# A change to a kernel

A Trainium2 kernel in Tile for eight cores. Each change is traced through the code before it is run; then its result is given, and at the end why.

## The inputs

From the reference program:

~~~python
D_MODEL = 2048
BATCH = 1
SEQ = 256
DEPTH = 1
PLE_DIM = 256
MIX_WIDTH = D_MODEL
HG_KEY = 128
HG_VAL = 128
HG_WIDTH = MIX_WIDTH // 2
HG_HEADS = HG_WIDTH // HG_KEY
ATT_HEAD_DIM = 128
ATT_WIDTH = MIX_WIDTH - HG_WIDTH
ATT_HEADS = ATT_WIDTH // ATT_HEAD_DIM
DILATED_BRANCHES = ((128, 1), (512, 4), (2048, 16))
ATT_BLOCK = 128
CHUNK = 64
D_FF = 5632
CONV_WIDTH = 3
EPS = 1e-6
IN_SIZES = (HG_WIDTH, HG_WIDTH, HG_WIDTH, HG_WIDTH, ATT_WIDTH, ATT_WIDTH, ATT_WIDTH)
IN_COLS = sum(IN_SIZES)
MEM_LEN = 256
HEAD_DIM = 128
N_CONV_GROUPS = 4
CONV_W = N_CONV_GROUPS * HEAD_DIM
CONV_K = 31
N_FOX_HEADS = 8
FOX_W = N_FOX_HEADS * HEAD_DIM
N_MEM_HEADS = 4
MEM_W = N_MEM_HEADS * HEAD_DIM
MIX_W = CONV_W + FOX_W + MEM_W
Q_BLOCK = 128
FORGET_BIAS_INIT = 2.0
D_IN = 3 * CONV_W + 4 * FOX_W + N_FOX_HEADS + 2 * MEM_W
_drawn_inputs = setup_float32
def setup_float32(seed=0):
    out = dict(first_inputs(seed))
    for name, value in second_inputs(seed + 1).items():
        if name != "x":
            out[name + "_2"] = value
    return out
def setup_float32(seed=0):
    import zlib
    import numpy as np
    out = dict(_drawn_inputs(seed))
    spreads = {}
    factors = {'conv_b': 3.489,
     'mem_2': 3.391,
     'norm_g_2': 4.972,
     'mem_norm_g_2': 8.0,
     'b_f_2': 64.0,
     'conv_b_2': 39.043,
     'conv_ln_g_2': 42.152,
     'conv_ln_b_2': 171.871,
     'w_mem_kv_2': 3.228}
    for name, (base, spread) in spreads.items():
        noise = np.random.default_rng([zlib.crc32(name.encode()), seed]).standard_normal(out[name].shape)
        drawn = base * np.exp(spread * noise) if base else spread * noise
        out[name] = __import__('jax').numpy.asarray(drawn.astype(out[name].dtype))
    for name, factor in factors.items():
        out[name] = (out[name] * factor).astype(out[name].dtype)
    return out
def setup_inputs():
    return {k: jnp.asarray(v).astype(jnp.bfloat16) for k, v in setup_float32(0).items()}
~~~

## The kernel

This version passes the check below. Parts that the changes do not touch are left out, as marked.

~~~python
import contextlib
import numpy as np
import ml_dtypes
import concourse.bass as bass
from concourse import mybir
F = mybir.ActivationFunctionType
ALU = mybir.AluOpType
AX = mybir.AxisListType
ET = mybir.EngineType
BF, F16, F32, U16 = mybir.dt.bfloat16, mybir.dt.float16, mybir.dt.float32, mybir.dt.uint16
EPS = 1e-6
NEG = -1e30
SCALE = 128 ** -0.5
def input_shard_spec():
    c = ("core_a", "core_b", "hbm")
    last2, last3 = (None, c), (None, None, c)
    return {
# ... lines 18 to 20 left out
        "mem_2": last3, "w_down": (None, c, None), "w_mem_kv_2": (None, c, None),
# ... lines 22 to 44 left out
def kernel(tc, ins, outs):
    nc = tc.nc
    V, A, P, T, S = nc.vector, nc.scalar, nc.gpsimd, nc.tensor, nc.sync
    GROUP = [list(range(8))]
# ... lines 49 to 51 left out
    HV = [slice(0, 128), slice(128, 256)]
    SYNC = mybir.DependencyInfo(mybir.DependencyClass.Sync, mybir.DependencyReason.DATA)
    with tc.sbuf_pool(name="w", bufs=1) as wp, tc.sbuf_pool(name="wz", bufs=1) as wz, \
            tc.sbuf_pool(name="wu", bufs=1) as wu, tc.sbuf_pool(name="wd", bufs=1) as wd, tc.sbuf_pool(name="wf", bufs=1) as wf, tc.sbuf_pool(name="wo", bufs=1) as wo, tc.sbuf_pool(name="a", bufs=1) as ap0, \
            tc.psum_pool(name="ps", bufs=8) as ps, contextlib.ExitStack() as stk:
        order = tc.manual_schedule(engines={ET.SP, ET.PE, ET.Pool})
        order.__enter__()
        ap = ap0
        cnt = [0]
        def sb(shape, dt=F16, tag=None, pool=None):
            pool = ap if pool is None else pool
            cnt[0] += 1
            nm = tag or f"t{cnt[0]}"
            return pool.tile(shape, dt, name=nm, tag=nm)
# ... lines 66 to 75 left out
        zb = reuse(wz, 28672)
        eb = reuse(wu, 45056)
        db = reuse(wd, 24576)
        fb = reuse(wf, 13312)
# ... lines 80 to 82 left out
        ob0 = reuse(wo, 8192)
# ... lines 84 to 93 left out
        def bank(dt=F32, n=512):
            return ps.tile([128, n], dt, name="b", tag="b")
        def load(out, in_, after=None):
            d = S.dma_start(out=out, in_=in_)
            if after is not None:
                tc.add_manual_dep(d.ins, after.ins.name, SYNC, reason="bulk load behind an exchange")
            return d
        def rows(src, n, pool=None, after=None):
            t = (pool or sb)([128, n], BF)
            load(t[:], src.rearrange("(o n) -> o n", o=1).to_broadcast([128, n]), after)
            return t
        xb = [eb([128, 2048], BF) for h in range(2)]
        eye32 = sb([128, 128], F32)
        pr1 = db([32, 128], BF)
        load(eye32[:], nc.inline_tensor(eye_c, name="eye_c")[:, :])
        load(xb[0][:], ins["x"][0, HV[0], :])
        load(pr1[:16], ins["ln_mix_pre"][0, :].rearrange("(a b) -> a b", b=128))
        load(pr1[16:], ins["ln_ffn_pre"][0, :].rearrange("(a b) -> a b", b=128))
        load(xb[1][:], ins["x"][0, HV[1], :])
        prm = db([64, 128], BF)
        pl = []
        def pload(out, in_):
            pl.append((out, in_))
        V.memset(prm[:], 0.0)
        cw, cb = ins["conv_w"][0], ins["conv_b"]
# ... lines 119 to 127 left out
        cflat = ins["conv_w_2"][0].rearrange("k c -> (k c)")
        pload(prm[44:59, :], cflat[:1920].rearrange("(m x) -> m x", x=128))
        pload(prm[59:60, :64], cflat[1920:].rearrange("(m x) -> m x", x=64))
        pload(prm[60:62, :], ins["ln_ffn_post"][0, :].rearrange("(a b) -> a b", b=128))
        pload(prm[62:64, :], ins["norm_g_2"][0, :].rearrange("(a b) -> a b", b=128))
        w_in = wz.tile([128, 16, 896], BF, name="w_in", tag="w_in", offset=0)
        wv = ins["w_in"][0].rearrange("(k p) c -> p k c", p=128)
        for k in range(0, 16, 2):
            load(w_in[:, k:k + 2], wv[:, k:k + 2])
            if k >= 4:
                for _ in range(3):
                    if pl:
                        load(*pl.pop(0))
        kbf = sb([128, 7 * 128], BF)
        load(kbf[:], nc.inline_tensor(bias_c, name="bias_c")[:, :])
        k16 = db([128, 8 * 128], F16)
        load(k16[:], nc.inline_tensor(masks_c, name="masks_c")[:, :])
        hgn = rows(ins["hgrn_norm"][0, :], 128, db)
        memb = fb0([128, 2, 256], BF)
        load(memb[:], ins["mem_2"][0].rearrange("(h p) c -> p h c", p=128))
        memg = rows(ins["mem_norm_g_2"][0, :], 256, db)
        wkv = sb([128, 2, 1024], BF, pool=wp)
        load(wkv[:], ins["w_mem_kv_2"][0].rearrange("(k p) c -> p k c", p=128))
        w_out = wo.tile([128, 16, 256], BF, name="w_out", tag="w_out", offset=0)
        load(w_out[:], ins["w_out"][0].rearrange("(k p) c -> p k c", p=128))
        xo = db([128, 2, 256], BF)
        load(xo[:], ins["x"][0, :, ds(pid * 256, 256)].rearrange("(h p) c -> p h c", p=128))
        wpost = rows(ins["ln_mix_post"][0, :], 256, db)
        wfpre = rows(ins["ln_ffn_pre"][0, ds(pid * 256, 256)], 256, db)
        w_pg = sb([128, 16, 256], BF, pool=wp)
        pgv = ins["w_pg"][0].rearrange("(k p) c -> p k c", p=128)
        def load_pg(k, after):
            load(w_pg[:, 4 * k:4 * k + 4], pgv[:, 4 * k:4 * k + 4], after)
        load_pg(0, None)
        load_pg(1, None)
        a2s = eb([128, 8, 256])
        a2r = db([128, 8, 256])
        mkr = sb([128, 2, 8, 194], tag="mkr")
# ... lines 166 to 170 left out
        st1s = [db([128, 1], F32) for _ in range(2)]
        st1 = [db([128, 8], F32) for _ in range(2)]
        st2s = [db([128, 1], F32) for _ in range(2)]
        st2 = [sb([128, 8], F32) for _ in range(2)]
        e2s = [db([128, 256]), sb([128, 256])]
        e2 = [sb([128, 8, 256], tag=f"e2{h}") for h in range(2)]
        junk2 = sb([128, 256], BF)
        eyeb = sb([128, 128], BF)
        eyep = sb([128, 384])
        eye16 = eyep[:, 128:256]
        oneb = sb([128, 1], BF)
        nhalf = sb([128, 1], F32)
        MQ = db([128, 7, 256])
# ... lines 184 to 189 stand in the diff
            inc = cc.remote_dma_broadcast_einops(dst, src, remote_sem=cc.sems[i], **kw)
            return cc.wait_inc(cc.sems[i], inc, acquire=[dst])
        def power(m, w=1):
            r = sb([128, w], F32)
            P.tensor_tensor(r[:], m, nhalf[:, :1].to_broadcast([128, w]), ALU.pow)
            return r
        def rstd(sums, n, w=1):
            m = sb([128, w], F32)
            V.tensor_scalar(m[:], sums, 1.0 / n, EPS, ALU.mult, ALU.add)
            return power(m[:], w)
        def rstd8(st, n=2048.0):
            m = sb([128, 1], F32)
            t = sb([128, 8], F32, tag="rs8")
            V.tensor_scalar(t[:], st, 1.0 / n, EPS, ALU.mult, ALU.add, accum_out=m[:])
            return power(m[:])
        def warm(n):
            b = bank()
            for i in range(n):
                T.matmul(b[:, :128], wk[:], wk[:], start=True, stop=True)
        def spread(r):
            b = bank()
            T.matmul(b[:, :128], r[:, 0:1].to_broadcast([128, 128]), eye32[:], start=True, stop=True)
            t = sb([128, 128], F32)
            A.activation(t[:], b[:, :128], F.Copy)
# ... lines 214 to 216 left out
        P.memset(nhalf[:], -0.5)
        P.memset(oneb[:], 1.0)
        P.memset(eyep[:, :128], 0.0)
        P.memset(eyep[:, 256:], 0.0)
        cc = tc.collective(replica_groups=GROUP, sems=13, shared_outs=[t[:] for t in ea_ + st1 + st2 + e2] + [a2r[:], mkr[:]])
        with cc as cc:
# ... lines 223 to 228 stand in the diff
            V.tensor_copy(eyeb[:], eye32[:])
            V.tensor_copy(eye16, eye32[:])
            lnm = db([128, 32], F32)
            xT = eb([128, 16, 256])
            junk = eb([128, 2048], BF)
            R1 = db([128, 256], F32)
            rr = []
# ... lines 236 to 246 left out
            def evac(hh, j, a, e):
                V.tensor_tensor(xT[:, 8 * j + a:8 * j + e, HV[hh]], xps[hh, j][:, a * 128:e * 128].rearrange("p (k t) -> p k t", t=128),
                                lnm[:, 8 * j + a:8 * j + e].unsqueeze(2).to_broadcast([128, e - a, 128]), ALU.mult)
# ... lines 250 to 253 left out
            for k in range(8):
                A.activation(xT[:, 8 + k, HV[1]], xps[1, 1][:, k * 128:k * 128 + 128], F.Copy, scale=lnm[:, 8 + k:9 + k])
            for hh in range(2):
                ss = sb([128, 1], F32)
                A.activation(junk[:], xb[hh][:], F.Square, accum_out=ss[:])
                rr.append(rstd(ss[:], 2048.0))
# ... lines 260 to 265 left out
            V.tensor_tensor(memn[:], memb[:], memg[:].unsqueeze(1).to_broadcast([128, 2, 256]), ALU.mult)
            msq = sb([128, 2], F32)
            for m in range(2):
                A.activation(junk2[:, :256], memb[:, m], F.Square, accum_out=msq[:, m:m + 1])
            memT = fb0([128, 2, 256])
            for u in range(7):
# ... lines 272 to 281 stand in the diff
                    for m in range(2):
                        for a in range(2):
                            T.transpose(b[:, a * 256 + m * 128:a * 256 + m * 128 + 128], memn[:, m, a * 128:a * 128 + 128], eye16)
                    A.activation(memT[:], b[:, :512].rearrange("p (a m) -> p a m", a=2), F.Copy)
            wpp = db([128, 256], F32)
            P.tensor_tensor(wpp[:], wpost[:], wfpre[:], ALU.mult)
            xw = db([128, 256], F32)
            P.tensor_tensor(xw[:], xo[:, 0], wfpre[:], ALU.mult)
            send(cc, 0, a2r[:], a2s[:], "R P S F -> S P R F")
            def seg(s):
                return a2r[:, ds((pid + 8 * s) // 7, 1), :].rearrange("p o t -> p (o t)")
            w_up = wu.tile([128, 16, 1024], BF, name="w_up", tag="w_up", offset=0)
            w_up2 = wu.tile([128, 16, 384], BF, name="w_up2", tag="w_up2", offset=32768)
            uv = ins["w_up"][0].rearrange("(k p) c -> p k c", p=128)
            UC = [(0, 384), (384, 704), (704, 1024), (1024, 1408)]
            def load_up(i, k, after):
                a, e = UC[i]
                o = a if a < 704 else a + 5632 - 704
                dst = w_up[:, 4 * k:4 * k + 4, a:e] if i < 3 else w_up2[:, 4 * k:4 * k + 4]
                return load(dst, uv[:, 4 * k:4 * k + 4, ds(pid * 704 + o, e - a)], after)
            for k in range(4):
                load_up(0, k, lastu)
            for k in range(2):
                load_up(1, k, lastu)
            w_pe = sb([128, 2, 256], BF, pool=wp)
            load(w_pe[:], ins["w_pe"][0].rearrange("(k p) c -> p k c", p=128), lastu)
            pb = sb([128, 2, 256], BF)
            load(pb[:], ins["p"][0, 0].rearrange("(h p) c -> p h c", p=128), lastu)
            mks = fb0([128, 2, 8, 194])
            for m in range(2):
                for n in range(2):
                    b = bank()
                    for a in range(2):
                        T.matmul(b[:], memT[:, a, m * 128:m * 128 + 128], wkv[:, a, n * 512:n * 512 + 512], start=a == 0, stop=a == 1)
                    if n == 0:
                        V.tensor_copy(mks[:, m, :, :128].rearrange("p (h e) c -> p h e c", e=2),
                                      b[:].rearrange("p (h o c) -> p h o c", h=4, o=1).to_broadcast([128, 4, 2, 128]))
# ... lines 319 to 358 stand in the diff
            for hh in range(2):
                nk = 128 * (hh + 1)
                b = bank()
                base = 0 if hh == 0 else 256
                T.matmul(b[:, :nk], eyeb[:], kbf[:, base:base + nk], start=True, stop=False)
# ... lines 364 to 393 stand in the diff
                T.matmul(b[:, 256:384], wm[:, :128], eyeb[:], start=True, stop=False)
                for i in range(2):
                    T.matmul(b[64 * i:64 * i + 32, 288 + 64 * i:320 + 64 * i], Kb[:, 5, o + 64 * i:o + 64 * i + 32],
# ... lines 397 to 404 stand in the diff
                    T.matmul(b[:, :128], sms[hh][:, j], tm[:, hh, 0], start=j == 0, stop=hh == 0 and j == 6)
                if hh == 1:
# ... lines 407 to 413 stand in the diff
            def rec_send(hh, oh):
                b = bank(F16, 1024)
# ... lines 416 to 428 stand in the diff
                ev = A.activation(eat_s[hh][:], b[:, :128], F.Copy)
# ... lines 430 to 444 stand in the diff
                for c in range(8):
                    T.matmul(wb[hh][:, :256], (erc, eat)[j][hh][:, c], w_out[:, 8 * j + c], start=j == 1 and c == 0, stop=j == 0 and c == 7)
            zb2 = reuse(wz, 28672)
# ... lines 448 to 455 stand in the diff
                else:
                    V.tensor_tensor(mw[:, hh], wb[hh][:, :256], wpost[:], ALU.mult)
            def st2_send(hh):
                ev = A.activation(junk2[:, :256], hr[hh][:], F.Square, accum_out=st2s[hh][:])
                send(cc, 9 + hh, st2[hh][:], st2s[hh][:])
                return ev
            def tsend(cc, i, hw, dst, src):
                b = bank(F16, 1024)
                for a in range(2):
                    T.transpose(b[:, a * 128:a * 128 + 128], hw[:, a * 128:a * 128 + 128], eye16)
# ... lines 466 to 492 stand in the diff
            mvp = sb([128, 2, 128])
            mkT = sb([128, 256])
            P.memset(mvp[:], 0.0)
            b = bank(BF, 1024)
            for hh in range(2):
# ... lines 498 to 501 left out
            r = rstd8(st1[1][:])
            V.scalar_tensor_tensor(hr[1][:], mw[:, 1], r[:], xo[:, 1], ALU.mult, ALU.add)
            tsend(cc, 8, hr[1], e2[1][:], e2s[1][:])
            pT = zb2([128, 2, 256], BF)
            V.tensor_copy(pT[:], b[:, :512].rearrange("p (a m) -> p a m", a=2))
            cpar = sb([128, 64], F32)
# ... lines 508 to 515 stand in the diff
            mrm = rstd(kv[:, :, 192:193].rearrange("p m o -> p (m o)"), 1.0, 2)
            mkn = zb2([128, 2, 128])
            for m in range(2):
                V.tensor_scalar(mkn[:, m], kv[:, m, :128], mrm[:, m:m + 1], None, ALU.mult)
                V.tensor_scalar(mvp[:, m, 64:], kv[:, m, 128:192], mrm[:, m:m + 1], None, ALU.mult)
            def embed():
# ... lines 522 to 525 left out
                A.activation(peT[:].rearrange("p h c t -> p c h t"), b[:].rearrange("p (c h t) -> p c h t", c=2, h=2), F.Copy, scale=0.5)
            e2x = ob0([128, 8, 256])
            e2v = e2[1][:].rearrange("p r (a t) -> p (r a) t", a=2)
            def weigh2(j, eng):
                eng.tensor_tensor(e2x[:].rearrange("p r (a t) -> p (r a) t", a=2)[:, 4 * j:4 * j + 4], e2v[:, 4 * j:4 * j + 4],
                                  lnm[:, 16 + 4 * j:20 + 4 * j].unsqueeze(2).to_broadcast([128, 4, 128]), ALU.mult)
        w_dn = wd.tile([128, 6, 2048], BF, name="w_dn", tag="w_dn", offset=0)
        w_pw = sb([64, 8, 64], BF, pool=wp)
        w_o2 = sb([128, 8, 2, 256], BF, pool=wp)
        up = fb([128, 11, 258])
        act = [fb([128, 6, 128]) for _ in range(2)]
        cv = fb([128, 11, 128])
        gl = fb([128, 6, 128])
        rss = [sb([128, 8, 256], tag=f"X{h}", pool=ap0) for h in range(2)]
        rs = [sb([128, 8, 256], tag=f"e1{h}") for h in range(2)]
        if True:
            P.memset(up[:, :, :2], 0.0)
            def cp(j, i):
                if i == 5:
                    o = 30 + j if j < 3 else 43
                elif j < 3:
                    o = (5 * j + i) if i < 5 else 15 + 5 * j + i - 6
# ... lines 548 to 550 left out
            marks = {}
# ... lines 552 to 554 left out
            def up_mm(hh, gi):
                g = GRP[gi]
                b = bank()
                for j, i in enumerate(g):
                    for k in range(16):
                        lhs = w_up[:, k, i * 128:i * 128 + 128] if i < 8 else w_up2[:, k, i * 128 - 1024:i * 128 - 896]
                        mm = T.matmul(b[:, j * 128:j * 128 + 128], lhs,
                                      (e2[0], e2x)[hh][:, k // 2, (k % 2) * 128:(k % 2) * 128 + 128], start=k == 0, stop=k == 15)
                        if k == 0:
                            marks[hh, i] = mm
                    if i == 2:
                        if hh == 0:
                            rr2.extend([rstd8(st2[j_][:]) for j_ in range(2)])
                        R2[hh] = spread(rr2[hh])
                return b
            def up_conv(hh, gi, b):
                g = GRP[gi]
                n = len(g)
                V.tensor_tensor(up[:, g[0]:g[0] + n, 2 + hh * 128:130 + hh * 128], b[:, :n * 128].rearrange("p (j t) -> p j t", j=n),
                                R2[hh][:].unsqueeze(1).to_broadcast([128, n, 128]), ALU.mult)
                if hh == 0:
                    if gi == 0:
                        embed()
                    for j in ((0, 1), (2, 3), ())[gi]:
                        weigh2(j, P)
                for i in g:
                    u = up[:, i, hh * 128:hh * 128 + 130]
                    A.activation(cv[:, i], u[:, 2:], F.Identity, bias=cp(3, i), scale=cp(2, i))
                    V.scalar_tensor_tensor(cv[:, i], u[:, 1:129], cp(1, i), cv[:, i], ALU.mult, ALU.add)
                    V.scalar_tensor_tensor(cv[:, i], u[:, :128], cp(0, i), cv[:, i], ALU.mult, ALU.add)
                if gi == 0:
                    gelu(gl[64:, 0:4], cv[:64, 0:4])
                    gelu(gl[:64, 1:5], cv[64:, 0:4])
                elif gi == 1:
                    gelu(gl[64:, 4:6], cv[:64, 4:6])
                    gelu(gl[:64, 5], cv[64:, 4])
            def gelu(o, i):
                A.activation(o, i, F.Gelu_apprx_tanh)
            def up_act(hh, gi):
                a = act[hh]
                if gi == 1:
                    V.tensor_tensor(a[64:, 0], gl[64:, 0], cv[64:, 5], ALU.mult)
                    V.tensor_tensor(a[:, 1:3], gl[:, 1:3], cv[:, 6:8], ALU.mult)
                elif gi == 2:
                    V.tensor_tensor(a[:, 3:6], gl[:, 3:6], cv[:, 8:11], ALU.mult)
            def ffn_up(hh, gi):
                up_conv(hh, gi, up_mm(hh, gi))
                up_act(hh, gi)
            db_ = [[None] * 4 for _ in range(2)]
            def ffn_down(hh, n, ks):
# ... lines 605 to 607 left out
                for k in ks:
                    kk = slice(0 if k else 64, 128)
                    mm = T.matmul(b[:], act[hh][kk, k], w_dn[kk, k, n * 512:n * 512 + 512], start=k == 0, stop=k == 5)
                    marks["d", hh, n, k] = mm
            def down_copy(hh, n):
                d = rss[hh][:, 2 * n:2 * n + 2].rearrange("p d c -> p (d c)")
                if hh == 1 and n == 3:
                    A.activation(d[:, :256], db_[hh][n][:, :256], F.Copy)
                    V.tensor_copy(d[:, 256:], db_[hh][n][:, 256:])
                elif n % 2:
# ... lines 618 to 625 stand in the diff
                T.transpose(b[:, a * 128:a * 128 + 128], hr[0][:, a * 128:a * 128 + 128], eye16)
            A.activation(hT0[:], b[:, :256], F.Copy)
            b = bank(F16, 1024)
            for m in range(2):
                T.transpose(b[:, m * 128:m * 128 + 128], mkn[:, m], eye16)
            V.tensor_copy(mkT[:], b[:, :256])
            dv = ins["w_down"][0, 64:, :].rearrange("(k p) c -> p k c", p=128)
            load(w_dn[64:, 0], ins["w_down"][0, :64, :], marks[0, 3])
            for k in range(5):
                load(w_dn[:, 1 + k], dv[:, k], marks[0, 4 + k])
            Dg = sb([128, 16, 64])
            eyeh = sb([128, 64])
            P.tensor_scalar(eyeh[:64], eyep[:64, 128:192], 0.5, None, ALU.mult)
# ... lines 639 to 645 stand in the diff
            def w2l(i, c, *m):
                for a in range(2):
                    load(w2[:, i, 8 * a:8 * a + 8], i2[:, 8 * a:8 * a + 8, ds(c, 128)], m[a])
            load(w2[:, 0, :, :64], i2[:, :, ds(pid * 64, 64)], marks[1, 1])
            load(w2[:, 0, :, 64:], i2[:, :, ds(pid * 64 + 512, 64)], marks[1, 2])
            wfl = sb([128, 2, 8], BF)
            load(wfl[:], ins["w_in_2"][0, ds(pid * 256, 256), 4608:4616].rearrange("(k p) c -> p k c", p=128), marks[1, 3])
            bfo = sb([128, 1], BF)
            load(bfo[:], ins["b_f_2"][:, ds(pid, 1)].to_broadcast([128, 1]), marks[1, 3])
            w2l(2, pid * 128 + 2560, marks[1, 4], marks[1, 6])
            cvb = rows(ins["conv_b_2"][0, :], 64, None, marks[1, 7])
            lng = rows(ins["conv_ln_g_2"][0, :], 64, None, marks[1, 7])
            lnb = rows(ins["conv_ln_b_2"][0, :], 64, None, marks[1, 7])
            fing = rows(ins["final_g_2"][:], 256, None, marks[1, 7])
            load(w_pw[:], ins["w_conv_pw_2"][0].rearrange("(k p) c -> p k c", p=64), marks[1, 7])
# ... lines 661 to 666 left out
            ecx = sb([128, 2, 8, 194], tag="mkr")
# ... lines 668 to 681 left out
            cc = c2.__enter__()
# ... lines 683 to 685 left out
            send(cc, 20, rs[0][:], rss[0][:], "R P S F -> S P R F")
            ub2 = reuse2(wu, 32768, 12288)
            w2l(1, pid * 128 + 1536, marks["d", 0, 0, 0], marks["d", 0, 1, 0])
            w2l(4, (pid // 2) * 128 + 5640, marks["d", 0, 2, 0], marks["d", 0, 3, 0])
# ... lines 690 to 700 left out
            hT = [hT0, e2s[1]]
# ... lines 702 to 705 left out
            def weigh(hh, b):
                marks["w", hh] = V.tensor_tensor(yw[hh][:].rearrange("p (a t) -> p a t", a=2), b[:, :256].rearrange("p (a t) -> p a t", a=2),
                                                 cpar[:, 60:62].unsqueeze(2).to_broadcast([128, 2, 128]), ALU.mult)
            def sq_y(hh, b):
                A.activation(sq[hh][:], b[:, :256], F.Square)
            def y_stats(hh):
                b = bank()
                for a in range(2):
                    marks["s", hh] = T.matmul(b[:, :1], sq[hh][:, col(a)], oneb[:], start=a == 0, stop=a == 1)
                A.activation(st3s[hh][:], b[:, :1], F.Copy)
                send(cc, hh, st3[hh][:], st3s[hh][:])
# ... lines 717 to 720 left out
            def scaled(eng, o, i, hh):
                eng.tensor_tensor(two(o), two(i), R4[hh][:].unsqueeze(1).to_broadcast([128, 2, 128]), ALU.mult)
            hp1 = ub2([128, 256], F32)
            def resid0():
# ... lines 725 to 727 left out
                V.tensor_tensor(h2T[0][:], t[:], hT[0][:], ALU.add)
            def resid0b():
                V.tensor_tensor(hb[0][:], h2T[0][:], peT[:, 0].rearrange("p c t -> p (c t)"), ALU.add)
            def resid1b():
                scaled(P, hb[1][:], yw[1][:], 1)
                P.tensor_tensor(hb[1][:], hb[1][:], hp1[:], ALU.add)
            def gate_mm(src, b=None, cols=(0, 1), mid=None):
                if b is None:
                    b = bank()
                for a in cols:
                    for k in range(16):
                        if a == 1 and k == 8 and mid is not None:
                            mid()
                        marks["g", a] = T.matmul(b[:, col(a)], w_pg[:, k, col(a)], src[:, k // 2, (k % 2) * 128:(k % 2) * 128 + 128], start=k == 0, stop=k == 15)
                return b
            sga = [[ub2([128, 128], F32) for _ in range(2)] for _ in range(2)]
            def gate_out(hh):
# ... lines 745 to 748 left out
                V.tensor_tensor(h3, t[:], hb[hh][:], ALU.add)
                for a in range(2):
                    V.tensor_scalar(e5s[hh][:, col(a)], h3T[hh][:, a], cpar[:, 62 + a:63 + a], None, ALU.mult)
                A.activation(sq[hh][:], h3, F.Square)
                send(cc, 4 + hh, e5[hh][:], e5s[hh][:])
            def logits(hh):
# ... lines 755 to 759 left out
                A.activation(st5s[hh][:], b[:, :9], F.Copy)
            def logits_send(hh):
                send(cc, 6 + hh, st5[hh][:], st5s[hh][:])
            R3, r3 = [None, None], [None, None]
            def scales(hh):
                r3[hh] = rstd8(st5[hh][:, :, 0])
# ... lines 766 to 772 left out
            w2l(3, pid * 128 + 3584, marks[1, 9], marks["s", 0])
            junk1 = sb([128, 1])
            A.activation(junk1[:], eyeh[:, :1], F.Exp)
            r4[0] = rstd8(st3[0][:])
# ... lines 777 to 779 left out
            P.tensor_tensor(hp1[:], e2s[1][:], peT[:, 1].rearrange("p c t -> p (c t)"), ALU.add)
# ... lines 781 to 783 left out
            send(cc, 2, e4[0][:], e4s[0][:])
# ... lines 785 to 787 left out
            send(cc, 21, rs[1][:], rss[1][:], "R P S F -> S P R F")
            tri, one = qb([128, 128], BF), qb([128, 128], BF)
            tri_d = nc.inline_tensor(tri_c, name="tri_c")
            load(tri[:], tri_d[:, :128], marks["d", 1, 3, 5])
            load(one[:], tri_d[:, 128:], marks["d", 1, 3, 5])
            load(w2[:, 6, :, :64], i2[:, :, ds(pid * 64 + 1024, 64)], marks["d", 1, 3, 5])
            bh = gate_mm(e2[1], None, (0,))
            resid0b()
            g0 = gate_mm(e4[0])
            for a in range(2):
                A.activation(sga[0][a][:], g0[:, col(a)], F.Tanh, scale=0.5)
# ... lines 799 to 801 left out
            send(cc, 3, e4[1][:], e4s[1][:])
            gate_mm(e2[1], bh, (1,))
            y_stats(1)
            warm(14)
            gate_out(0)
            r4[1] = rstd8(st3[1][:])
            gb = [bank(), bank()]
            for a in range(2):
                for k in range(16):
# ... lines 811 to 815 left out
                    marks["g", a] = T.matmul(gb[a][:, :128], w_pg[:, k, col(a)], e4[1][:, k // 2, (k % 2) * 128:(k % 2) * 128 + 128], start=k == 0, stop=k == 15)
            load(w2[:, 6, :, 64:], i2[:, :, ds(pid * 64 + 6152, 64)], marks["s", 1])
            load(w2[:, 5, :8], i2[:, :8, ds(pid * 128 + 4616, 128)], marks["g", 0])
            for a in range(2):
                V.tensor_tensor(sga[1][a][:], gb[a][:, :128], R4[1][:], ALU.mult)
                V.tensor_tensor(sga[1][a][:], bh[:, col(a)], sga[1][a][:], ALU.add)
                A.activation(sga[1][a][:], sga[1][a][:], F.Tanh, scale=0.5)
# ... lines 823 to 838 left out
            def proj(hh, i):
# ... lines 840 to 842 left out
                marks["p", hh, i] = mm
                return b
            def silu2(dst, x2, eng, tag):
                t = sb(list(x2.shape), F32, tag=f"silu{tag}")
                A.activation(t[:], x2, F.Tanh)
                if eng is P:
                    P.tensor_tensor(t[:], t[:], x2, ALU.mult)
                    P.tensor_tensor(dst, t[:], x2, ALU.add)
                    return
                eng.scalar_tensor_tensor(dst, t[:], 1.0, x2, ALU.add, ALU.mult)
            def conv_in(hh, b):
# ... lines 854 to 856 left out
                A.activation(sgb[:], t0[64:, :], F.Tanh, scale=0.5)
                V.scalar_tensor_tensor(U2[:64, 30 + hh * 128:158 + hh * 128], sgb[:], 1.0, t0[:64, :], ALU.add, ALU.mult)
                V.scalar_tensor_tensor(U2[64:, 29 + hh * 128:157 + hh * 128], sgb[:], 1.0, t0[:64, :], ALU.add, ALU.mult)
            def conv(hh):
# ... lines 861 to 864 left out
                V.scalar_tensor_tensor(cvy[hh][:], b[:, :64], 1.0, cvb[:], ALU.mult, ALU.add, accum_out=stcs[hh][:, 0:1])
                A.activation(junk2[:, :64], cvy[hh][:], F.Square, accum_out=stcs[hh][:, 1:2])
                send(cc, 8 + hh, stc[hh][:], stcs[hh][:])
            nm = [sb([128, 1], F32) for _ in range(2)]
            rc = [None, None]
            def conv_norm_a(hh):
                s2 = sb([128, 2], F32)
                V.tensor_reduce(s2[:], stc[hh][:].rearrange("p r s -> p s r"), AX.X, ALU.add)
                V.tensor_scalar(nm[hh][:], s2[:, 0:1], -1.0 / 512, None, ALU.mult)
                vr = sb([128, 1], F32)
                V.scalar_tensor_tensor(vr[:], s2[:, 0:1], nm[hh][:], s2[:, 1:2], ALU.mult, ALU.add)
                V.tensor_scalar(vr[:], vr[:], 512 * EPS, 512 * EPS, ALU.add, ALU.max)
                rc[hh] = power(vr[:])
            def conv_norm_b(hh):
                P.tensor_scalar(cvy[hh][:], cvy[hh][:], nm[hh][:], rc[hh][:], ALU.add, ALU.mult)
                P.tensor_tensor(cvy[hh][:], cvy[hh][:], lnw[:], ALU.mult)
                P.tensor_tensor(cvy[hh][:], cvy[hh][:], lnb[:], ALU.add)
# ... lines 882 to 884 left out
            def conv_send(hh, cvs):
                b = bank(F16, 1024)
                T.transpose(b[:64, :128], cvs[:], eye16)
                A.activation(ecs[hh][:], b[:64, :128], F.Copy)
                send(cc, 10 + hh, ec[hh][:], ecs[hh][:])
            def sm1(b, nk, tag):
                mx = sb([128, 1], F32, tag=f"mx{tag}")
                V.tensor_reduce(mx[:], b[:, :nk], AX.X, ALU.max, negate=True)
                p_ = sb([128, nk], tag=f"p{tag}")
                den = sb([128, 1], F32, tag=f"dn{tag}")
                A.activation(p_[:], b[:, :nk], F.Exp, bias=mx[:], accum_out=den[:])
                return p_, den
            def sm2(pd, eng=None):
                p_, den = pd
                V.reciprocal(den[:], den[:])
                (eng or V).tensor_scalar(p_[:], p_[:], den[:], None, ALU.mult)
            def ptrans(p_, nk, tag):
                b2 = bank(F16, 1024)
                for j in range(nk // 128):
                    T.transpose(b2[:, j * 128:j * 128 + 128], p_[:, j * 128:j * 128 + 128], eye16)
                pt = sb([128, nk], tag=f"pt{tag}")
                A.activation(pt[:], b2[:, :nk], F.Copy)
# ... lines 907 to 909 left out
            def ev_k(hh, b):
                V.tensor_tensor(fkT[:, HV[hh]], b[:, :128], R3[hh][:], ALU.mult)
            def fox_v(hh):
# ... lines 913 to 915 left out
                A.activation(fvt[:, hh], b[:, :128], F.Copy, scale=r3[hh][:])
# ... lines 917 to 928 left out
            def forget(hh):
                t = sb([128, 1], F32)
                V.tensor_reduce(t[:], st5[hh][:, :, ds(pid + 1, 1)].rearrange("p r o -> p (r o)"), AX.X, ALU.add)
                V.scalar_tensor_tensor(zz[:, hh:hh + 1], t[:], r3[hh][:], bfo[:], ALU.mult, ALU.add)
            def forget_log():
                A.activation(nlf[:], zz[:], F.Softplus, scale=-1.0)
                A.activation(junk1[:], zz[:, :1], F.Exp, scale=0.0)
# ... lines 936 to 944 left out
            def fox_scores(hh):
                b = bank()
                def add(o, h, m, stop):
                    for i in range(3):
                        T.matmul(o, nls[i][:, h:h + 1].to_broadcast([128, 128]), m, start=False, stop=stop and i == 2)
                o = b[:, hh * 128:hh * 128 + 128]
                T.matmul(o, eyeb[:], kbf[:, 768:896], start=True, stop=False)
                T.matmul(o, fqT[hh][:], fkT[:, HV[hh]], start=False, stop=False)
                if hh == 1:
                    add(o, 0, one[:], False)
                add(o, hh, tri[:], True)
                if hh == 1:
                    T.matmul(b[:, :128], fqT[1][:], fkT[:, :128], start=True, stop=False)
                    add(b[:, :128], 0, tri[:], True)
                return b
            def fox_out(hh, pt):
# ... lines 961 to 964 left out
                send(cc, 12 + hh, efx[hh][:], fxs[hh][:])
# ... lines 966 to 1071 left out
~~~

## The check

Each version is built for the chip and then run in the instruction-level simulator with its race detector on. The run must end, and the outputs must be finite and agree with the reference within bounds. A version can fail by a data race, a semaphore race, a deadlock, NaN or inf, wrong values, a read of memory that it has not written, or a refusal by the build. The simulator fills memory that was never written with NaN and refuses most reads of bytes that still belong to an earlier tile. Tile gives a tile its slot at its first write; tiles of one tag take their slots in the order in which the code first writes them, while other ready work may be reordered; a deadlock over slots is found when the kernel is built.

## Change 1, to the kernel above

~~~diff
--- before.py
+++ after.py
@@ -184,6 +184,7 @@
         MK = db([128, 7, 256])
         wm = db([128, 512], BF)
         wk = sb([128, 128], BF)
+        jk = sb([128, 1])
         def send(cc, i, dst, src, rearrange=None):
             kw = dict(rearrange=rearrange) if rearrange else dict(repeat="R p f -> S p R f")
             dst = dst.unsqueeze(2) if len(dst.shape) == 2 else dst
@@ -223,6 +224,7 @@
             P.memset(a2s[:], 0.0)
             P.memset(MQ[:], 1.0)
             P.memset(MK[:], 1.0)
+            A.activation(jk[:], nhalf[:], F.Exp)
             b = bank()
             for i in range(8):
                 T.matmul(b[:], wm[:, :128], wm[:], start=True, stop=True)
@@ -272,10 +274,10 @@
                 for k in range(KS, 16):
                     T.matmul(acc[u][:, :256], w_in[:, k, u * 128:u * 128 + 128], xT[:, k], start=False, stop=k == 15)
                 if u == 0:
+                    rb = bank()
                     for hh in range(2):
-                        rb = bank()
-                        T.matmul(rb[:, :128], rr[hh][:, 0:1].to_broadcast([128, 128]), eye32[:], start=True, stop=True)
-                        A.activation(R1[:, HV[hh]], rb[:, :128], F.Copy)
+                        T.matmul(rb[:, HV[hh]], rr[hh][:, 0:1].to_broadcast([128, 128]), eye32[:], start=True, stop=True)
+                    A.activation(R1[:], rb[:, :256], F.Copy)
                 lastu = V.tensor_tensor(a2s[:, ds((pid * 7 + u) % 8, 1), :], acc[u][:, :256].unsqueeze(1), R1[:].unsqueeze(1), ALU.mult)
                 if u == 5:
                     b = bank(F16, 1024)
@@ -319,40 +321,22 @@
                     else:
                         A.activation(mks[:, m, :, 128:192], b[:].rearrange("p (d c) -> p d c", d=8), F.Copy)
                 V.tensor_scalar(mks[:, m, :, 192:194], msq[:, m:m + 1].unsqueeze(2).to_broadcast([128, 8, 2]), 1.0 / 2048, 0.0, ALU.mult, ALU.add)
+            order.__exit__(None, None, None)
+            order = tc.manual_schedule()
+            order.__enter__()
             th = zb([128, 2, 256], F32)
             Qb = zb([128, 9, 256])
             Kb = zb([128, 8, 256])
             fx = zb([128, 256])
-            first = A.activation(th[:, 0], seg(1), F.Tanh, scale=0.5)
+            A.activation(th[:, 0], seg(1), F.Tanh, scale=0.5)
             A.activation(th[:, 1], seg(0), F.Tanh, scale=0.5)
-            V.tensor_scalar(fx[:], th[:, 0], 0.5, 0.5, ALU.mult, ALU.add)
-            V.tensor_scalar(Kb[:, 0], th[:, 0], -0.25, 0.25, ALU.mult, ALU.add)
-            V.scalar_tensor_tensor(Qb[:, 0], th[:, 1], 1.0, seg(0), ALU.add, ALU.mult)
-            V.tensor_scalar(hgn[:], hgn[:], 0.5, None, ALU.mult)
-            Tl = [fx]
-            for l in range(7):
-                nb = 128 >> l
-                Tv = Tl[-1][:].rearrange("p (b e) -> p b e", e=2)
-                Tn = zb([128, nb])
-                V.tensor_tensor(Tn[:], Tv[:, :, 0], Tv[:, :, 1], ALU.mult)
-                H = 1 << l
-                def side(t, e):
-                    return t.rearrange("p (b e h) -> p b e h", e=2, h=H)[:, :, e]
-                A.activation(side(MQ[:, l], 1), Tv[:, :, 0:1].to_broadcast([128, nb, H]), F.Copy)
-                A.activation(side(MK[:, l], 0), Tv[:, :, 1:2].to_broadcast([128, nb, H]), F.Copy)
-                Tl.append(Tn)
-            V.tensor_tensor(Qb[:, 1], Qb[:, 0], fx[:], ALU.mult)
-            for l in range(7):
-                V.tensor_tensor(Qb[:, l + 2], Qb[:, l + 1], MQ[:, l], ALU.mult)
-                (P if l < 4 else V).tensor_tensor(Kb[:, l + 1], Kb[:, l], MK[:, l], ALU.mult)
-            for m in range(2):
-                send(cc, 11 + m, mkr[:, m], mks[:, m], "R P S F -> S P R F")
             tm = zb([128, 2, 3, 128])
+            tmb = []
             for hh in range(2):
                 b = bank(F16, 1024)
                 for j, s in enumerate((2, 3, 6)):
                     T.transpose(b[:, j * 128:j * 128 + 128], seg(s)[:, HV[hh]], eye16)
-                V.tensor_copy(tm[:, hh], b[:, :384].rearrange("p (j c) -> p j c", j=3))
+                tmb.append(b)
             aqs = zb([128, 256])
             V.tensor_scalar(aqs[:], seg(4), SCALE, None, ALU.mult)
             sc = []
@@ -364,30 +348,80 @@
                 T.matmul(b[:, :nk], eyeb[:], kbf[:, base + nk:base + 2 * nk], start=False, stop=False)
                 T.matmul(b[:, :nk], aqs[:, HV[hh]], seg(5)[:, :nk], start=False, stop=True)
                 sc.append(b)
-            prs = []
+            V.tensor_scalar(fx[:], th[:, 0], 0.5, 0.5, ALU.mult, ALU.add)
+            V.tensor_scalar(Kb[:, 0], th[:, 0], -0.25, 0.25, ALU.mult, ALU.add)
+            Tl = [fx]
+            def level(l):
+                nb = 128 >> l
+                Tv = Tl[-1][:].rearrange("p (b e) -> p b e", e=2)
+                H = 1 << l
+                if l < 6:
+                    Tn = zb([128, nb])
+                    V.tensor_tensor(Tn[:], Tv[:, :, 0], Tv[:, :, 1], ALU.mult)
+                    Tl.append(Tn)
+                def side(t, e):
+                    return t.rearrange("p (b e h) -> p b e h", e=2, h=H)[:, :, e]
+                A.activation(side(MQ[:, l], 1), Tv[:, :, 0:1].to_broadcast([128, nb, H]), F.Copy)
+                A.activation(side(MK[:, l], 0), Tv[:, :, 1:2].to_broadcast([128, nb, H]), F.Copy)
+            def qstep(l):
+                V.tensor_tensor(Qb[:, l + 2], Qb[:, l + 1], MQ[:, l], ALU.mult)
+            def kstep(l, eng):
+                eng.tensor_tensor(Kb[:, l + 1], Kb[:, l], MK[:, l], ALU.mult)
+            level(0)
+            V.scalar_tensor_tensor(Qb[:, 0], th[:, 1], 1.0, seg(0), ALU.add, ALU.mult)
+            level(1)
+            V.tensor_tensor(Qb[:, 1], Qb[:, 0], fx[:], ALU.mult)
+            mxs, prs, dens = [], [], []
+            def sm_max(hh):
+                mx = sb([128, 1], F32)
+                V.tensor_reduce(mx[:], sc[hh][:, :128 * (hh + 1)], AX.X, ALU.max, negate=True)
+                mxs.append(mx)
+            for l in range(3):
+                kstep(l, P)
+            qstep(0)
+            level(2)
+            qstep(1)
+            level(3)
+            sm_max(0)
+            qstep(2)
+            level(4)
+            sm_max(1)
+            qstep(3)
+            level(5)
+            qstep(4)
+            level(6)
+            kstep(3, V)
+            qstep(5)
+            kstep(4, V)
+            qstep(6)
+            kstep(5, V)
+            kstep(6, V)
+            V.tensor_scalar(hgn[:], hgn[:], 0.5, None, ALU.mult)
+            for m in range(2):
+                send(cc, 11 + m, mkr[:, m], mks[:, m], "R P S F -> S P R F")
+            for hh in range(2):
+                A.activation(tm[:, hh], tmb[hh][:, :384].rearrange("p (j c) -> p j c", j=3), F.Copy)
             for hh in range(2):
                 nk = 128 * (hh + 1)
-                mx = sb([128, 1], F32)
-                V.tensor_reduce(mx[:], sc[hh][:, :nk], AX.X, ALU.max, negate=True)
                 pr = zb([128, nk])
                 den = sb([128, 1], F32)
-                A.activation(pr[:], sc[hh][:, :nk], F.Exp, bias=mx[:], accum_out=den[:])
-                V.reciprocal(den[:], den[:])
-                V.tensor_scalar(pr[:], pr[:], den[:], None, ALU.mult)
+                A.activation(pr[:], sc[hh][:, :nk], F.Exp, bias=mxs[hh][:], accum_out=den[:])
                 prs.append(pr)
+                dens.append(den)
             gw = zb([128, 2, 128], F32)
             tg = zb([128, 2, 128], F32)
             A.activation(tg[:], tm[:, :, 1], F.Tanh, scale=0.5)
             gh = zb([128, 2, 128], F32)
-            P.tensor_tensor(gh[:], tm[:, :, 1], hgn[:].unsqueeze(1).to_broadcast([128, 2, 128]), ALU.mult)
-            V.scalar_tensor_tensor(gw[:], tg[:], 1.0, gh[:], ALU.add, ALU.mult)
+            def sm_norm(hh):
+                V.reciprocal(dens[hh][:], dens[hh][:])
+                P.tensor_scalar(prs[hh][:], prs[hh][:], dens[hh][:], None, ALU.mult)
             sms = [zb([128, 7, 128]) for _ in range(2)]
             def rec_scores(hh):
                 o = 128 * hh
                 b = bank()
                 for j in range(4):
                     T.matmul(b[:, j * 128:j * 128 + 128], Kb[:, max(j - 1, 0), HV[hh]], Qb[:, j, HV[hh]], start=True, stop=True)
-                V.tensor_tensor(sms[hh][:, :4], b[:].rearrange("p (j t) -> p j t", j=4), k16[:, :512].rearrange("p (j t) -> p j t", j=4), ALU.mult)
+                b0 = b
                 b = bank()
                 for j in range(2):
                     T.matmul(b[:, j * 128:j * 128 + 128], Kb[:, 3 + j, HV[hh]], Qb[:, 4 + j, HV[hh]], start=True, stop=True)
@@ -397,8 +431,9 @@
                              Qb[:, 6, o + 64 * i + 32:o + 64 * i + 64], start=False, stop=False)
                 T.matmul(b[:64, 320:384], Kb[:, 6, o:o + 64], Qb[:, 7, o + 64:o + 128], start=False, stop=False)
                 T.matmul(b[:, 256:384], wm[:, :128], eyeb[:], start=False, stop=True)
+                V.tensor_tensor(sms[hh][:, :4], b0[:].rearrange("p (j t) -> p j t", j=4), k16[:, :512].rearrange("p (j t) -> p j t", j=4), ALU.mult)
+                A.activation(sms[hh][:, 6], b[:, 256:384], F.Copy)
                 V.tensor_tensor(sms[hh][:, 4:6], b[:, :256].rearrange("p (j t) -> p j t", j=2), k16[:, 512:768].rearrange("p (j t) -> p j t", j=2), ALU.mult)
-                A.activation(sms[hh][:, 6], b[:, 256:384], F.Copy)
             def rec_out(hh):
                 b = bank()
                 for j in range(7):
@@ -407,7 +442,9 @@
                     T.matmul(b[:, :128], sx[:], tm[:, 0, 0], start=False, stop=True)
                 ss = sb([128, 1], F32)
                 A.activation(junk2[:, :128], b[:, :128], F.Square, accum_out=ss[:])
-                r = rstd(ss[:], 128.0)
+                return b, rstd(ss[:], 128.0)
+            def rec_norm(hh, br):
+                b, r = br
                 oh = zb([128, 128])
                 V.scalar_tensor_tensor(oh[:], b[:, :128], r[:], gw[:, hh], ALU.mult, ALU.mult)
                 return oh
@@ -416,13 +453,15 @@
                 T.transpose(b[:, :128], oh[:], eye16)
                 V.tensor_copy(erc_s[hh][:], b[:, :128])
                 send(cc, 3 + hh, erc[hh], erc_s[hh][:])
-            def att_out(hh):
+            def att_T(hh):
                 nk = 128 * (hh + 1)
                 b = bank(F16, 1024)
                 for j in range(hh + 1):
                     T.transpose(b[:, j * 128:j * 128 + 128], prs[hh][:, j * 128:j * 128 + 128], eye16)
                 pT2 = zb([128, nk])
-                V.tensor_copy(pT2[:], b[:, :nk])
+                A.activation(pT2[:], b[:, :nk], F.Copy)
+                return pT2
+            def att_out(hh, pT2):
                 b = bank()
                 for j in range(hh + 1):
                     T.matmul(b[:, :128], tm[:, j, 2], pT2[:, j * 128:j * 128 + 128], start=j == 0, stop=j == hh)
@@ -430,15 +469,23 @@
                 load_up(1, 2 + hh, ev)
                 send(cc, 1 + hh, eat[hh], eat_s[hh][:])
             rec_scores(0)
-            att_out(0)
+            sm_norm(0)
+            sm_norm(1)
+            P.tensor_tensor(gh[:], tm[:, :, 1], hgn[:].unsqueeze(1).to_broadcast([128, 2, 128]), ALU.mult)
             rec_scores(1)
             b = bank()
             T.matmul(b[:, :128], Kb[:, 7, :128], Qb[:, 8, 128:], start=True, stop=True)
             sx = zb([128, 128])
             A.activation(sx[:], b[:, :128], F.Copy)
-            oh0 = rec_out(0)
-            att_out(1)
-            oh1 = rec_out(1)
+            pT0 = att_T(0)
+            ro0 = rec_out(0)
+            V.scalar_tensor_tensor(gw[:], tg[:], 1.0, gh[:], ALU.add, ALU.mult)
+            oh0 = rec_norm(0, ro0)
+            pT1 = att_T(1)
+            ro1 = rec_out(1)
+            att_out(0, pT0)
+            att_out(1, pT1)
+            oh1 = rec_norm(1, ro1)
             mw = zb([128, 2, 256], F32)
             wb = [bank() for _ in range(2)]
             def mix(hh, j):
@@ -448,8 +495,7 @@
             mwp = zb2([128, 256], F32)
             hr = [zb2([128, 256]) for _ in range(2)]
             def st1_send(hh):
-                ev = A.activation(junk2[:, :256], wb[hh][:, :256], F.Square, accum_out=st1s[hh][:])
-                load_pg(2 + hh, ev)
+                A.activation(junk2[:, :256], wb[hh][:, :256], F.Square, accum_out=st1s[hh][:])
                 send(cc, 5 + hh, st1[hh][:], st1s[hh][:])
                 if hh == 0:
                     V.tensor_tensor(mwp[:], wb[0][:, :256], wpp[:], ALU.mult)
@@ -466,27 +512,27 @@
                 c = V.tensor_copy(src, b[:, :256])
                 send(cc, i, dst, src)
                 return c
-            order.__exit__(None, None, None)
-            order = tc.manual_schedule()
-            order.__enter__()
+            rec_send(0, oh0)
             mix(0, 1)
-            rec_send(0, oh0)
+            rec_send(1, oh1)
             mix(1, 1)
-            rec_send(1, oh1)
+            warm(4)
             mix(0, 0)
             st1_send(0)
             mix(1, 0)
+            warm(8)
+            r = rstd8(st1[0][:])
+            hw0 = zb2([128, 256])
+            V.scalar_tensor_tensor(hw0[:], mwp[:], r[:], xw[:], ALU.mult, ALU.add)
+            st1_send(1)
+            ev = tsend(cc, 7, hw0, e2[0][:], e2s[0][:])
+            for k in range(4):
+                load_up(2, k, ev)
             kvb = bank()
             for r_ in range(8):
                 T.matmul(kvb[:, :194], eye16, mkr[:, 0, r_], start=r_ == 0, stop=r_ == 7)
             for r_ in range(8):
                 T.matmul(kvb[:, 256:450], eye16, mkr[:, 1, r_], start=r_ == 0, stop=r_ == 7)
-            r = rstd8(st1[0][:])
-            hw0 = zb2([128, 256])
-            V.scalar_tensor_tensor(hw0[:], mwp[:], r[:], xw[:], ALU.mult, ALU.add)
-            st1_send(1)
-            ev = tsend(cc, 7, hw0, e2[0][:], e2s[0][:])
-            load_up(2, 0, ev)
             V.tensor_tensor(mw[:, 0], wb[0][:, :256], wpost[:], ALU.mult)
             V.scalar_tensor_tensor(hr[0][:], mw[:, 0], r[:], xo[:, 0], ALU.mult, ALU.add)
             peT = sb([128, 2, 2, 128])
@@ -508,8 +554,6 @@
             V.tensor_copy(cpar[:], b_[:, :64])
             st2_send(0)
             ev = st2_send(1)
-            for k in range(1, 4):
-                load_up(2, k, ev)
             for k in range(4):
                 load_up(3, k, ev)
             kv = kvb[:].rearrange("p (m c) -> p m c", m=2)
@@ -618,8 +662,10 @@
                     V.tensor_copy(d, db_[hh][n][:])
                 else:
                     A.activation(d, db_[hh][n][:], F.Copy)
-            for gi in range(3):
-                ffn_up(0, gi)
+            ffn_up(0, 0)
+            ffn_up(0, 1)
+            ffn_up(1, 0)
+            ffn_up(0, 2)
             hT0 = sb([128, 256])
             b = bank(F16, 1024)
             for a in range(2):
@@ -639,7 +685,6 @@
             P.tensor_scalar(eyeh[64:], eyep[64:, 192:256], 0.5, None, ALU.mult)
             for m in range(16):
                 P.tensor_scalar(Dg[:, m], eyeh[:], cpar[:, 44 + m:45 + m], None, ALU.mult)
-            ffn_up(1, 0)
             ffn_up(1, 1)
             w2 = wz.tile([128, 7, 16, 128], BF, name="w2", tag="w2", offset=0)
             i2 = ins["w_in_2"][0].rearrange("(k p) c -> p k c", p=128)
~~~

### Trace

1. The diff, in order.
   - New tile `jk` `[128, 1]` F16.
   - A table-warming `A.activation(jk[:], nhalf[:], F.Exp)`.
   - One bank `rb` instead of two, filling `R1` in one copy.
   - `manual_schedule()` for all engines now starts before `th`.
   - `level`, `qstep`, `kstep` replace the loops over `MQ`, `MK`, `Qb`, `Kb`. Banks `tmb` and `sc` are held longer.
   - The softmax is split into `sm_max` and `sm_norm`. `gh` moves later.
   - `rec_out`/`rec_norm` and `att_T`/`att_out` are split.
   - `load_pg(2 + hh, ev)` leaves `st1_send`. The sends are reordered, two `warm` calls are added, and the `load_up(2, …)` loads are regrouped.
   - `ffn_up(1, 0)` moves before `ffn_up(0, 2)`.

2. `jk`: the input `nhalf` is written by `P.memset(nhalf[:], -0.5)` before it. `jk` adds 2 bytes of payload and is read by no printed line. The types are legal for ScalarE.

3. `rb`: is one half lost, since both matmuls have `start=True` in one bank? The Trainium skill's PSUM page says the second start clears status bits over the bank, not data. The outputs are columns 0:128 and 128:256, and neither accumulates further. `A.activation(R1[:], rb[:, :256], F.Copy)` therefore reads two good halves.

4. Banks: can eight slots lock up? First writes run `tmb` 2, `sc` 2, `rec_scores(0)` 2, `rec_scores(1)` 2, which makes eight. The ninth is the `sx` bank. The `tmb` banks are freed by the two `tm` copies and the `sc` banks by the two `F.Exp` activations, all issued before `rec_scores(0)`. None of these needs the ninth bank. The `ro0` bank is freed by `rec_norm(0, ro0)` before `att_T(1)`. `ro1` stays live over two `att_out` banks, well under eight. No cycle shows here.

5. `level`: `Tv` is taken from `Tl[-1]` before `Tl.append(Tn)`. At l=0 it is `fx`, 256 wide, and nb is 128. At l=3 nb is 16 and `Tv` has 32 elements. At l=6 nb is 2 and `Tv` has 4 elements, and the unused product is skipped. The shapes agree.

6. Order of `MK` writes against `kstep`. `level(0)` and `level(1)` are called, then `for l in range(3): kstep(l, P)`, then `qstep(0)` and `level(2)`. `kstep(0)` reads `MK[:, 0]` and `kstep(1)` reads `MK[:, 1]`, both written. Who wrote `MK[:, 2]` before `kstep(2)`? Only `P.memset(MK[:], 1.0)`. `level(2)` follows in code order, so its write becomes a write-after-read that waits for `kstep(2)`. `Kb[:, 3]` becomes `Kb[:, 2] * 1`, without the level-2 decay, and every later `Kb` level inherits it. In the old loop all levels preceded all steps. This is a certain value error: `Kb[:, 3]` feeds the score matmuls from `Kb[:, 3 + j]` onward. The read is of written memory, so nothing stops there.

7. `qstep`: `qstep(2)` follows `level(2)` and `level(3)`, `qstep(5)` follows `level(6)`, and `qstep(6)` comes after that. `kstep(3)` to `kstep(6)` also come after `level(6)`. Only `kstep(2)` is early.

8. `hgn`: the halving `V.tensor_scalar(hgn[:], hgn[:], 0.5, …)` precedes the moved `gh` product in code, and `gw` reads `gh` after that. `sm_norm` reads `dens` after both Exp activations, and `att_T(0)` transposes `prs[0]` after `sm_norm(0)`. GpSimd touches only SBUF tiles in these lines. These close.

9. `w_pg`: who loads its 16 k-rows? `load_pg(k, after)` fills `4 * k:4 * k + 4`. `load_pg(0, None)` and `load_pg(1, None)` fill rows 0 to 7. Rows 8 to 15 came from `load_pg(2 + hh, ev)` in `st1_send`, with hh 0 and 1. That line is removed, and no added line anywhere in the diff calls `load_pg`. Some unchanged lines are left out; a call there would have loaded the same rows a second time in the passing version, and none is printed.

10. The reads of those rows: `gate_mm` runs `for k in range(16)` with `w_pg[:, k, col(a)]`. The first printed call is `bh = gate_mm(e2[1], None, (0,))`. At k=0 and k=7 the rows are loaded; at k=8 the matmul loads weights from bytes that no printed line writes. `w_pg` is its own tile in `wp`, so the bytes hold the simulator's NaN fill. The loop over `gb` repeats this for both column halves. The result would reach `sga` through Tanh and then the gated output.

11. FFN reorder. Is `e2x` complete for `up_mm(1, 0)`? `weigh2` parts 0, 1 are issued at `ffn_up(0, 0)` and parts 2, 3 at `ffn_up(0, 1)`, so yes. `rr2` is filled at hh=0, i=2, before `spread(rr2[1])`. The convolution carry `up[:, i, 128:130]` for i 0 to 3 exists.

12. What of the shared `gl`? It is a single tile, not one per half. `ffn_up(1, 0)` writes `gl[64:, 0:4]` and `gl[:64, 1:5]` with second-half values. Then `ffn_up(0, 2)` computes `a[:, 3:6]` from `gl[:, 3:6]`: `gl[64:, 3]`, `gl[:64, 3]` and `gl[:64, 4]` now belong to half 1. Part of `act[0][:, 3:5]` is the wrong product. Tile keeps this code order, so it is a second certain value error, with no race. `cv[:, 8:11]` itself is untouched by group 0.

13. Remaining places: `load_up(2, k, ev)` for k 0 to 3 all wait on the `tsend` copy and cover all 16 rows. `marks[0, 4 + k]` reaches index 8, set in `ffn_up(0, 2)`, which still precedes those loads. The `rec_send` order 3, 4 uses distinct collective indices. These close.

14. Ranking. Steps 6 and 12 give finite wrong numbers that only the final comparison would meet. Step 10 has the gate matmul take half of its weights from memory never written, on every schedule, and is met during the run before any output is compared. The forecast is an unwritten read; the remaining doubt is mainly a load in the unprinted lines, in which case wrong values would be expected instead.

Verdict before the run: it reads memory that it has not written, or goes out of bounds (chance of passing: 2 in 100).

### Result

The version read memory that it had not written, or went out of bounds.

~~~text
concourse.bass_interp.WorkerFailure: Worker process crashed during simulation: 1 (exit code 1), 2 (exit code 1), 3 (exit code 1), 4 (exit code 1), 5 (exit code 1), 6 (exit code 1), 7 (exit code 1), 8 (exit code 1)
Worker 1 raised RuntimeError: Attempt to read data for sbuf tensor t15_179 (id: 22) accessed memory that's uninitialized
(The other workers' errors are in this exception's `raised`, and on stderr.)
~~~

## Trying a fix

Steps 9 and 10 found it: the SBUF tensor t15_179 (id: 22) is likely `w_pg`, the fifteenth counted tile if left-out helpers count too. All eight workers fail alike. The repair restores `load_pg(2 + hh, ev)`, and mends steps 6 and 12.

~~~diff
--- before.py
+++ after.py
@@ -377,8 +377,9 @@
                 V.tensor_reduce(mx[:], sc[hh][:, :128 * (hh + 1)], AX.X, ALU.max, negate=True)
                 mxs.append(mx)
-            for l in range(3):
+            for l in range(2):
                 kstep(l, P)
             qstep(0)
             level(2)
+            kstep(2, P)
             qstep(1)
             level(3)
@@ -496,5 +497,6 @@
             hr = [zb2([128, 256]) for _ in range(2)]
             def st1_send(hh):
-                A.activation(junk2[:, :256], wb[hh][:, :256], F.Square, accum_out=st1s[hh][:])
+                ev = A.activation(junk2[:, :256], wb[hh][:, :256], F.Square, accum_out=st1s[hh][:])
+                load_pg(2 + hh, ev)
                 send(cc, 5 + hh, st1[hh][:], st1s[hh][:])
                 if hh == 0:
@@ -665,6 +667,7 @@
             ffn_up(0, 0)
             ffn_up(0, 1)
-            ffn_up(1, 0)
+            u10 = up_mm(1, 0)
             ffn_up(0, 2)
+            up_conv(1, 0, u10)
             hT0 = sb([128, 256])
             b = bank(F16, 1024)
~~~

All 16 rows of `w_pg` are written before `gate_mm`. `kstep(2, P)` now reads the decay that `level(2)` wrote, and the second half's Gelu results enter `gl` only after `act[0]` has used the first half's. No tile is added; one bank is held across `ffn_up(0, 2)`, far below eight. The remaining risk is an ordering fault in the fully manual schedule, or one resting on left-out lines, hidden so far by the early stop. Chance of passing: 80 in 100.

The patched version passed the check.

It was not run on a chip. The patch cures the fault: all 16 rows of `w_pg` are loaded. It gives up the removal of the load from `st1_send`, and the early `up_conv(1, 0)`, keeping its matmuls early. No run tested the `kstep` and `gl` hunks alone. The tile's name rests partly on left-out helpers. "All eight workers fail alike" says too much: all exit with code 1, but only worker 1's error is printed.

## Why change 1 failed

The deciding rule, that unwritten bytes may as a rule not be read, comes from the check and its message; the missing rows come from the code. Before the change, `load_pg(2 + hh, ev)` in `st1_send`, called with `hh` 0 and 1, filled rows 8 to 15 ahead of the gate matmuls. A chip would be harmed too: the gate would multiply by whatever those bytes held (not run).

The trace in hindsight. Steps 9 and 10 decided it, and both hold. Step 9's open doubt, a load in left-out lines, is closed by the crash and by the pass once the deleted call was back.

The value faults of steps 6 and 12 stand in the failing code, but the run stopped before any comparison, so no run showed them alone. The patched version has neither: `kstep(2, P)` follows `level(2)`, and `up_conv(1, 0, u10)` writes `gl` only after `ffn_up(0, 2)` has read it.

The bank count in step 4 rested on printed lines only; the patched version built and ran with the banks of that attention part unchanged; the patch moved only `kstep(2, P)` there, which uses no bank.

To carry over. When a change deletes or moves a load, list the slices of its destination tile that are read later and find who writes each one before its first read.
